# A change to a kernel

A Trainium2 kernel in raw Bass. Each change is traced through the code before it is run; then its result is given, and at the end why.

## The inputs

From the reference program:

~~~python
D_MODEL = 1024
BATCH = 1
SEQ = 1024
DEPTH = 1
DEC_BATCH = 8
DEC_SEQ = 4
PAST_LEN = 4096
PAGE_SIZE = 128
N_HEADS = 8
QK_NOPE = 64
QK_ROPE = 32
V_DIM = 64
Q_LORA = 384
KV_LORA = 256
CONV_DIM = 512
CONV_WIDTH = 31
D_FF = 2816
N_MEM = 256
MEM_HEADS = 4
MEM_HEAD_DIM = D_MODEL // MEM_HEADS
ROPE_BASE = 10000.0
EPS = 1e-6
QUERY_BLOCK = 128
NEG_INF = -1e30
ATTN_SCALE = (QK_NOPE + QK_ROPE) ** -0.5
MEM_SCALE = MEM_HEAD_DIM ** -0.5
D_IN = Q_LORA + KV_LORA + QK_ROPE + 2 * CONV_DIM
D_MIX = N_HEADS * V_DIM + CONV_DIM
kernel_name = 'hymba_mla_conformer_macaron_decoder_step'
~~~

The reference program's inputs, by name, type and shape:

~~~text
x_prompt: float32 [1, 1024, 1024]
x_sample: float32 [8, 4, 1024]
mem_prompt: float32 [1, 256, 1024]
cache_kv_latent: float32 [1, 320, 128, 256]
cache_k_rope: float32 [1, 320, 128, 32]
state_conv: float32 [1, 8, 30, 512]
cache_mem_k: float32 [1, 8, 256, 4, 256]
cache_mem_v: float32 [1, 8, 256, 4, 256]
page_table: int32 [8, 32]
ffn1_norm: float32 [1, 1024]
ffn1_w_gate: float32 [1, 1024, 2816]
ffn1_w_up: float32 [1, 1024, 2816]
ffn1_w_down: float32 [1, 2816, 1024]
mix_norm: float32 [1, 1024]
w_in: float32 [1, 1024, 1696]
q_norm: float32 [1, 384]
w_q_up: float32 [1, 384, 768]
kv_norm: float32 [1, 256]
w_k_up: float32 [1, 256, 8, 64]
w_v_up: float32 [1, 256, 8, 64]
conv_w: float32 [1, 31, 512]
conv_b: float32 [1, 512]
conv_ln_g: float32 [1, 512]
conv_ln_b: float32 [1, 512]
w_out: float32 [1, 1024, 1024]
cross_norm: float32 [1, 1024]
mem_norm: float32 [1, 1024]
w_cq: float32 [1, 1024, 1024]
w_mk: float32 [1, 1024, 1024]
w_mv: float32 [1, 1024, 1024]
w_co: float32 [1, 1024, 1024]
ffn2_norm: float32 [1, 1024]
ffn2_w_gate: float32 [1, 1024, 2816]
ffn2_w_up: float32 [1, 1024, 2816]
ffn2_w_down: float32 [1, 2816, 1024]
final_norm: float32 [1024]
~~~

## The kernel

This version passes the check below. Parts that the changes do not touch are left out, as marked.

~~~python
from contextlib import ExitStack
import numpy as np
import concourse.bass as bass
from concourse import mybir
F32 = mybir.dt.float32
F32R = mybir.dt.float32r
I32 = mybir.dt.int32
ALU = mybir.AluOpType
ACT = mybir.ActivationFunctionType
AX_X = mybir.AxisListType.X
P = 128
D_MODEL = 1024
SEQ = 1024
DEC_BATCH = 8
# ... lines 15 to 17 left out
N_HEADS = 8
# ... lines 19 to 21 left out
V_DIM = 64
Q_LORA = 384
KV_LORA = 256
CONV_DIM = 512
CONV_WIDTH = 31
D_FF = 2816
N_MEM = 256
# ... lines 29 to 34 left out
MEM_SCALE = MEM_HEAD_DIM ** -0.5
NS = DEC_BATCH * DEC_SEQ
T = SEQ + NS
NTT = 3
TT = T // NTT
KC = D_MODEL // P
QT = SEQ // P
# ... lines 42 to 49 left out
HALVES = N_PAGES // HALF_PAGES
UNITS = DEC_BATCH * HALVES
SLOTS = 5
US = PAST + SEQ + DEC_BATCH * (PAST + DEC_SEQ)
U_S0 = PAST + SEQ
# ... lines 55 to 64 stand in the diff
G_FFN1, G_MIX, G_CROSS, G_MEM, G_FFN2, G_FINAL = (8 * i for i in range(6))
G_Q = 48
G_KV = 51
G_CONVB = 53
G_LNG = 57
G_LNB = 61
N_G = 65
C_IDENT = 0
# ... lines 73 to 79 left out
C_ROW = C_FOLD + P
C_COS = -(-(C_ROW + 1) // 8) * 8
# ... lines 82 to 112 left out
        self.eng, self.sem, self.base, self.n, self.stack = eng, sem, 0, 0, []
# ... lines 114 to 125 left out
def hybrid_layer(nc, a, o):
    ctx = ExitStack()
    with ctx:
        base0 = -(-nc.sbuf_base // 32) * 32
        limit = nc.sbuf_usable_end
        def at(name, shape, off, dt=F32):
            size = 4
            for s in shape[1:]:
                size *= s
            assert off + size <= limit, (name, off, size, limit)
            return nc.alloc_sbuf_tensor_at(name, shape, dt, offset=off)
# ... lines 137 to 144 left out
        x_off = cur[0]
        x_res = put("x_res", [P, KC, T])
        raw_off = cur[0]
        w_raw = put("w_raw", [P, 2, 1024])
        w_hi = put("w_hi", [P, 2, 1024], F32R)
# ... lines 150 to 152 left out
        const_off = cur[0]
        const = put("const", [P, N_C])
        gains = put("gains", [P, N_G])
        conv_w = put("conv_w", [P, 4, CONV_WIDTH])
        epsc = put("epsc", [P, 1])
        rows = put("rows", [P, UNITS], I32)
        small_off = cur[0]
        small = put("small", [P, 64])
# ... lines 161 to 164 left out
        rest = cur[0]
        ident = const[:, C_IDENT:C_IDENT + P]
        ones = const[:, C_ONES:C_ONES + P]
        h_hi = at("h_hi", [P, KC, T], rest, F32R)
        h_lo = at("h_lo", [P, KC, T], rest + 4 * KC * T, F32R)
        h_end = rest + 8 * KC * T
# ... lines 171 to 175 left out
        vrows = at("vrows", [N_G, P], h_end + 8192)
        cwrows = at("cwrows", [CONV_WIDTH, CONV_DIM], h_end + 8192 + 512)
        y_out = at("y_out", [P, 2, D_MODEL], rest)
        def norm_tiles(tag, off):
            sz = 4 * TT
            return dict(sq=at("sq" + tag, [P, 4, TT], off), xn=at("xn" + tag, [P, 4, TT], off + 4 * sz),
                        rt=at("rt" + tag, [P, 2, TT], off + 8 * sz), rs=at("rs" + tag, [P, 2, TT], off + 10 * sz))
        def late_tiles(tag, squares, factors, sums, roots):
            return dict(sq=at("sq" + tag, [P, NTT, TT], squares), rs=at("rs" + tag, [P, NTT, TT], factors),
                        acc=at("acc" + tag, [P, NTT, TT], sums), rt=at("rt" + tag, [P, 2, TT], roots))
# ... lines 186 to 190 left out
        o_off = (limit - 4 * 9 * 512) // 32 * 32
        uy_off = o_off - 4 * 5 * US
        uy_off = uy_off // 32 * 32
        o_nat = at("o_nat", [P, QT + 1, N_HEADS * V_DIM], o_off)
        nt_mix = norm_tiles("_mix", o_off)
        uy = at("uy", [P, 5, US], uy_off)
# ... lines 197 to 223 left out
        kr_off = rest + SLOT
        c_off = [rest] + [kr_off + 8 * ROW_KEYS * QK_ROPE + n * SLOT for n in range(SLOTS - 1)]
        c_nat = [at("c_nat%d" % n, [P, ROW_KEYS, KV_LORA], off) for n, off in enumerate(c_off)]
        kr_nat = at("kr_nat", [P, 2, ROW_KEYS * QK_ROPE], kr_off)
        wk_raw = at("wk_raw", [P, 2, 1024], hi_off)[:, :, 512:1024]
        wk_t = at("wk_t", [QK_NOPE, N_HEADS, KV_LORA], c_off[4])
# ... lines 230 to 269 stand in the diff
        xq_s = at("xq_s", [P, KC, NS], xt_off + 4096)
        nt_cross = late_tiles("_cross", h_end, xt_off + 5120, h_end + 20 * TT, h_end + 12 * TT)
        ck = at("ck", [P, 2, 2, D_MODEL], rest)
        cv = at("cv", [P, 2, 2, D_MODEL], rest + 16384)
        ck_t = at("ck_t", [P, KC, N_MEM], rest + 32768)
        cs = at("cs", [NS, 2, MEM_HEADS * N_MEM], rest + 40960)
        cp_t = at("cp_t", [P, 8, NS], rest + 49152)
        ps = ctx.enter_context(nc.psum_tensor("ps", [P, 8, 512], F32))
        sems = {}
        def sem(name):
            if name not in sems:
                sems[name] = ctx.enter_context(nc.semaphore(name))
# ... lines 282 to 291 stand in the diff
        def product(pe, out, slot, c0, m, hi, lo, start, stop, first_of_unit=False):
            mm = pe.matmul(out, w_hi[:, slot, c0:c0 + m], hi, start=start, stop=False)
            if first_of_unit:
                mm.then_inc(w_used, 1)
            pe.matmul(out, w_hi[:, slot, c0:c0 + m], lo, start=False, stop=False)
            return pe.matmul(out, w_lo[:, slot, c0:c0 + m], hi, start=False, stop=stop)
        gains_in_d, pages_in, aux_landed, rows_done = (
# ... lines 299 to 307 left out
        kv_stored, cs_stored, mkv_stored = sem("kv_stored"), sem("cs_stored"), sem("mkv_stored")
# ... lines 309 to 317 left out
        x_moved, ropes_in, wq_split = sem("x_kept_and_back"), sem("ropes_in"), sem("wq_split")
        x_keep = nc.dram_tensor("x_keep", (P, KC * T), F32, kind="Internal").ap()
        (wkt_pe, wkt_act, ql_mm, ql_done, turned_pe, turned_act, turned_dve, sc_mm, mx_done, mx_mm, nmr_done, nmb_done,
         dexp_done, dpt_mm, dpt_act, dpt_dve, dsums, pv_done, ob_done, ot_mm, ol_done, cvs) = (
            sem(n) for n in ("wkt_pe", "wkt_act", "ql_mm", "ql_done", "keys_turned", "keys_taken_act", "keys_taken_dve",
# ... lines 323 to 334 stand in the diff
            sem(n) for n in ("ckt_pe", "ckt_act", "ckt_dve", "csc_mm", "cnm", "cexp", "cpn", "cpt_pe", "cpt_act",
                             "cpv_done", "cacc", "coh_pe", "coh_act", "coh_dve", "yt_pe", "y_act"))
        chain = sem("dve_chain")
        steps = Steps(nc.vector, chain)
        SETS = [(t, range(h0, h0 + n)) for t in range(QT) for n in [4 if t < 2 else 2 if t < 4 else 1]
                for h0 in range(0, N_HEADS, n)]
# ... lines 341 to 378 left out
        CONV_TOTAL = 4 * (CONV_WIDTH + 1)
        TURNS = 9
        ACT_TURNS = (0, 2, 3, 5, 6, 8)
        TURN_OF = [(0, 0), (0, 1), (0, 2), (0, 3), None, (1, 0), (1, 1), (1, 2), (1, 3)]
        def key_turn_taken(h, i):
            on_act = sum(x <= i for x in ACT_TURNS)
            if i in ACT_TURNS:
                return turned_act, len(ACT_TURNS) * h + on_act
            return turned_dve, (TURNS - len(ACT_TURNS)) * h + i + 1 - on_act
# ... lines 388 to 411 left out
            def split_all(self):
                return self.split_done(len(self.tiles) - 1)
# ... lines 414 to 441 left out
            def pe(self, pe):
                for tt, (c0, w) in enumerate(self.tiles):
                    if tt >= 2:
                        pe.wait_ge(self.s_rt, self.ot + tt - 1)
                    for k in range(self.n):
                        i = tt * self.n + k
                        pe.wait_ge(self.s_sq, self.of + i + 1)
                        pe.matmul(ps[:, 6 + tt % 2, 0:w], ones, self.nt["sq"][:, i % 4, 0:w],
                                  start=(k == 0), stop=(k == self.n - 1)).then_inc(self.s_ms, 1)
# ... lines 451 to 500 left out
            def split_all(self):
                return self.split_done(NTT - 1)
# ... lines 503 to 541 left out
            def root(self, act, tt):
                act.wait_ge(self.s_ms, self.of + KC * (tt + 1))
                if tt >= 2:
                    act.wait_ge(self.s_rs, self.ot + tt - 1)
                act.activation(self.nt["rt"][:, tt % 2, :], ps[:, 6 + tt % 2, 0:TT], ACT.Sqrt, bias=epsc[:, 0:1],
                               scale=1.0 / D_MODEL).then_inc(self.s_rt, 1)
            def recip(self, dve, tt):
                dve.wait_ge(self.s_rt, self.ot + tt + 1)
                dve.reciprocal(self.rs[:, tt, :], self.nt["rt"][:, tt % 2, :]).then_inc(self.s_rs, 1)
# ... lines 551 to 568 left out
            def act(self, act, ready, roots=True):
                for s, v in ready:
                    act.wait_ge(s, v)
                self.splits(lambda tt, k: self.high(act, tt, k), (lambda tt: self.root(act, tt)) if roots else None)
            def dve(self, dve, recips=True):
                self.splits(lambda tt, k: self.low(dve, tt, k), (lambda tt: self.recip(dve, tt)) if recips else None)
# ... lines 575 to 714 left out
        def linear_loads(sp, u0, w, kc, n_units, cols):
            wr = w.rearrange("(k p) f -> p k f", p=P)
            with sp.Fori(0, n_units // 2) as m:
                for s in range(2):
                    sp.wait_ge(w_split, u0 + 2 * m + s - 1)
                    sp.dma_start(w_raw[:, s, 0:kc * cols].rearrange("p (k f) -> p k f", k=kc),
                                 wr[:, :, bass.ds((2 * m + s) * cols, cols)]).then_inc(w_landed[s], 16)
        class Linear:
            mm_done, taken = sem("linear_mm"), sem("linear_taken")
# ... lines 724 to 726 left out
            def pe(self, pe):
                with pe.Fori(0, KC // 2) as m:
                    for s in range(2):
                        pe.wait_ge(w_split, self.u0 + 2 * m + s + 1)
                        for tt in range(NTT):
                            for ready, value in self.h_ready(tt):
                                pe.wait_ge(ready, value)
                            pe.wait_ge(self.taken, self.o + NTT * (2 * m + s) + tt + 1)
                            for k in range(KC):
                                mm = product(pe, ps[:, NTT * s + tt, 0:TT], s, k * P, P,
# ... lines 737 to 747 stand in the diff
                            x = x_res[:, bass.ds(2 * m + s, 1), tt * TT:(tt + 1) * TT]
                            dve.tensor_tensor(x, x, ps[:, NTT * s + tt:NTT * s + tt + 1, 0:TT],
# ... lines 750 to 755 stand in the diff
                        for tt in range(NTT):
                            act.wait_ge(self.taken, self.o + 2 * NTT + NTT * (2 * m + s) + tt + 1)
                            self.nxt.square(act, 2 * m + s, tt)
        ffn1_n, mix_n = LateNorm(G_FFN1, nt_ffn), LateNorm(G_MIX, nt_ffn)
        ffn1 = FFN(0, 0, ffn1_n, mix_n, a["ffn1_w_gate"][0], a["ffn1_w_up"][0], a["ffn1_w_down"][0], [])
        z_dve, z_mm, gate_rs = sem("z_dve"), sem("z_mm"), sem("conv_gate_scaled")
        kv_n = Norm(2, KV_LORA, G_KV, TILES, nt_mix, lambda k, c0, w: z[:, 3 + k, c0:c0 + w],
                    lambda k, c0, w: ckv_hi[:, k, c0:c0 + w], lambda k, c0, w: ckv_lo[:, k, c0:c0 + w],
                    inplace=lambda k, c0, w: z[:, 3 + k, c0:c0 + w], pool_low=True)
        q_n = Norm(3, Q_LORA, G_Q, TILES, nt_mix, lambda k, c0, w: z[:, k, c0:c0 + w],
                   lambda k, c0, w: cq_hi[:, k, c0:c0 + w], lambda k, c0, w: cq_lo[:, k, c0:c0 + w],
# ... lines 767 to 775 stand in the diff
        ffn2 = FFN(1, U_FFN2, ffn2_n, fin_n, a["ffn2_w_gate"][0], a["ffn2_w_up"][0], a["ffn2_w_down"][0],
                   [(w_co.taken, w_co.TOTAL)])
        TOK = [(t * P, P) for t in range(QT)] + [(SEQ, NS)]
# ... lines 779 to 781 left out
        def _(sp):
            sp.dma_start(const[:, :], a["const"]).then_inc(const_in, 16)
            for i, (c0, w) in enumerate(TOK):
                if i >= 2:
                    sp.wait_ge(xt_done, 2 * (i - 1))
                src = a["x_prompt"][0, c0:c0 + w, :] if i < QT else a["x_sample"].rearrange("b t d -> (b t) d")
# ... lines 788 to 836 left out
            sp.wait_ge(ropes_in, 16 * N_HEADS)
            for r in range(2):
                sp.wait_ge(rope_done, NTT * (r + 1))
                for n in range(4):
# ... lines 841 to 857 stand in the diff
                sp.dma_start(ck[:, b, :, :], a["cache_mem_k"][0, b].rearrange("(t p) h d -> p t (h d)", p=P)).then_inc(ck_landed[b], 16)
                sp.dma_start(cv[:, b, :, :], a["cache_mem_v"][0, b].rearrange("(t p) h d -> p t (h d)", p=P)).then_inc(cv_landed[b], 16)
            with sp.Fori(1, DEC_BATCH // 2) as i:
                for half in range(2):
                    sp.wait_ge(ckt_pe, 4 * (2 * i + half - 1))
                    sp.dma_start(ck[:, half, :, :], a["cache_mem_k"][0, bass.ds(2 * i + half, 1)].rearrange("a (t p) h d -> p (a t) (h d)", p=P)).then_inc(ck_landed[half], 16)
# ... lines 864 to 867 left out
            for i, (c0, w) in enumerate(TOK):
                sp.wait_ge(y_act, 2 * (i + 1))
                dst = o[0][0, c0:c0 + w, :] if i < QT else o[1].rearrange("b t d -> (b t) d")
# ... lines 871 to 877 left out
        def _(pool):
            pool.memset(epsc[:, :], EPS).then_inc(eps_in, 1)
            def split(m, s, first=False, w=1024):
                n = 2 * m + s
                pool.wait_ge(w_landed[s], 16 * (m + 1))
                if not first:
                    wait_apart(pool, w_used, n)
                pool.tensor_copy(w_hi[:, s, 0:w], w_raw[:, s, 0:w]).then_inc(w_hi_done, 1)
                low_part(m, s, w)
            def low_part(m, s, w=1024):
                pool.wait_ge(w_hi_done, 2 * m + s + 1)
                pool.tensor_tensor(w_lo[:, s, 0:w], w_raw[:, s, 0:w], w_hi[:, s, 0:w].bitcast(F32),
                                   ALU.subtract).then_inc(w_split, 1)
# ... lines 891 to 912 left out
            for h in range(UNITS):
# ... lines 914 to 919 left out
                elif h >= SLOTS:
                    pool.wait_ge(pv_done, h - SLOTS + 1)
                index = bass.IndirectOffsetOnAxis(ap=rows[:, h:h + 1], axis=0)
                pool.indirect_dma_start(c_nat[slot(h)[0]][:, :, :].rearrange("p k c -> p (k c)"), None, c_rows, index)\
                    .then_inc(c_in[slot(h)[0]], 16)
                if h >= 2:
# ... lines 926 to 938 stand in the diff
        def _(pe):
            pe.wait_ge(const_in, 16)
            for i, (c0, w) in enumerate(TOK):
                pe.wait_ge(x_landed[i % 2], 16 * (i // 2 + 1))
                for b, ev in ((0, xt_act), (1, xt_dve)):
                    if i >= 2:
                        pe.wait_ge(ev, i - 1)
                    for k in range(4):
                        f0 = (4 * b + k) * P
                        mm = pe.transpose(ps[:, 2 * (i % 2) + b, k * P:k * P + w], x_in[0:w, i % 2, f0:f0 + P],
# ... lines 949 to 959 stand in the diff
            with pe.Fori(0, 3) as m:
                for s in range(2):
                    pe.wait_ge(w_split, U_WIN + 2 * m + s + 1)
# ... lines 963 to 1224 left out
            mm.then_inc(ql_mm, 1)
            pe.wait_ge(ql_done, 7)
            for b in range(DEC_BATCH):
                out = ps[0:NS, 6, b * NS:(b + 1) * NS]
                pe.matmul(out, q_rows[:, 0, b, :], c_s[:, 0, :], start=True, stop=False)
                pe.matmul(out, q_rows[:, 1, b, :], c_s[:, 1, :], start=False, stop=False)
# ... lines 1231 to 1260 stand in the diff
                    pe.wait_ge(lmu, tt - 1)
                for k in range(4):
                    mm = pe.matmul(ps[:, 4 + tt % 2, 0:w], ones, uy[:, k, c0:c0 + w], start=(k == 0), stop=(k == 3))
                mm.then_inc(lm_mm, 1)
            def ln_variances(tt):
                c0, w = TILES[tt]
                if tt >= 2:
                    pe.wait_ge(lrt, tt - 1)
                for k in range(4):
# ... lines 1270 to 1309 stand in the diff
                for s in range(2):
                    pe.wait_ge(w_split, U_CQ + 2 * h + s + 1)
                    for tt in range(NTT):
                        pe.wait_ge(*cross_n.split_done(tt))
                        for k in range(KC):
                            mm = product(pe, ps[:, NTT * s + tt, 0:TT], s, k * P, P, h_hi[:, k, tt * TT:(tt + 1) * TT],
# ... lines 1316 to 1415 left out
        def _(act):
# ... lines 1417 to 1511 left out
            def d_exp(b, d):
# ... lines 1513 to 1516 left out
                if d < 2:
                    rows, out, src = P, p_soft[:, d * 512:(d + 1) * 512], ps[:, 4 + d, :]
                else:
                    rows, out, src = NS, p_soft[0:NS, 1024:1024 + NS], s_new[:, b, :]
                act.activation(out, src, ACT.Exp, bias=d_stat[0:rows, 1, b:b + 1], scale=1.0,
                               accum_out=d_sum[0:rows, b, d:d + 1]).then_inc(dexp_done, 1)
            def d_probs(b):
                act.wait_ge(dpt_mm, 3 * b + 2)
                if b:
# ... lines 1526 to 1531 stand in the diff
                    act.wait_ge(wkt_pe, 4)
                for i in ACT_TURNS:
                    if h < UNITS:
                        keys_taken(h, i)
                    if h % 2 == 0 and 2 <= h <= UNITS and i >= 5:
# ... lines 1537 to 1548 stand in the diff
                if tt >= 2:
                    act.wait_ge(lsub, 4 * (tt - 1))
                act.activation(ln_mu[:, tt % 2, 0:w], ps[:, 4 + tt % 2, 0:w], ACT.Copy, scale=1.0 / CONV_DIM).then_inc(lmu, 1)
                for k in range(4):
                    act.wait_ge(lsub, 4 * tt + k + 1)
                    if tt >= 1:
                        act.wait_ge(lv_mm, 4 * (tt - 1) + k + 1)
                    act.activation(ln_sq[:, k, 0:w], uy[:, k, c0:c0 + w], ACT.Square).then_inc(lsq, 1)
            def ln_root(tt):
                c0, w = TILES[tt]
                act.wait_ge(lv_mm, 4 * (tt + 1))
                if tt >= 2:
                    act.wait_ge(lsc, 5 * (tt - 1))
                act.activation(ln_rt[:, tt % 2, 0:w], ps[:, 6 + tt % 2, 0:w], ACT.Sqrt, bias=epsc[:, 0:1],
                               scale=1.0 / CONV_DIM).then_inc(lrt, 1)
            def ln_silus(tt):
# ... lines 1565 to 1616 stand in the diff
                    if t >= 2:
                        act.wait_ge(xt_pe, QT * h + t - 1)
                    act.activation(xp[:, t % 2, :], ps[:, t % 2, 0:N_MEM], ACT.Exp, bias=stat(1, t),
                                   scale=MEM_SCALE, accum_out=stat(2, t)).then_inc(xexp, 1)
# ... lines 1621 to 1675 left out
        def _(dve):
            ffn1_n.start(dve)
            for i, (c0, w) in enumerate(TOK):
                dve.wait_ge(xt_done, 2 * i + 2)
                dve.tensor_copy(x_res[:, 4:8, c0:c0 + w],
# ... lines 1681 to 1689 stand in the diff
            steps.mark(dve.memset(kr_s[:, :], 0.0))
            dve.wait_ge(gains_in, 2)
            ffn1.dve(dve)
            dve.nop().then_inc(z_dve, 2 * NTT)
            dve.nop().then_inc(u_mul, 4)
            dve.nop().then_inc(gate_rs, NTT)
# ... lines 1696 to 1878 left out
            for h in range(UNITS + 3):
# ... lines 1880 to 1885 left out
                for i in range(TURNS):
# ... lines 1887 to 1895 left out
                    if h % 2 == 1 and 3 <= h <= UNITS + 1:
                        b = (h - 3) // 2
                        if i == 1:
# ... lines 1899 to 1904 stand in the diff
                        dve.tensor_copy(q_rp[32 * j:32 * j + NS, :, j, :, :], ps[32 * j:32 * j + NS, 5, 0:N_HEADS * NS].rearrange(
                            "p (h b t) -> p b h t", h=N_HEADS, b=DEC_BATCH)).then_inc(ql_done, 1)
                    dve.wait_ge(ql_mm, 2)
                    for k in range(2):
                        dve.tensor_copy(q_lat[:, k, :, :, :], ps[:, 4, k * 256:(k + 1) * 256].rearrange(
                            "p (h b t) -> p b h t", h=N_HEADS, b=DEC_BATCH)).then_inc(ql_done, 1)
                    dve.wait_ge(ql_mm, 3)
                    steps.mark(dve.tensor_tensor(s_new[:, :, :], ps[0:NS, 6, 0:DEC_BATCH * NS].rearrange("p (b n) -> p b n", b=DEC_BATCH),
# ... lines 1913 to 1915 left out
                    steps.mark(dve.tensor_reduce(d_mx[0:NS, :, 2:3], s_new[:, :, :], AX_X, ALU.max))
                    steps.wait()
# ... lines 1918 to 1929 stand in the diff
                for k in range(4):
                    x = uy[:, k, c0:c0 + w]
                    dve.tensor_tensor(x, x, ln_mu[:, tt % 2, 0:w], ALU.subtract).then_inc(lsub, 1)
            def ln_scaled(tt):
                c0, w = TILES[tt]
                dve.wait_ge(lrt, tt + 1)
                dve.reciprocal(ln_rs[:, tt % 2, 0:w], ln_rt[:, tt % 2, 0:w]).then_inc(lsc, 1)
                dve.wait_ge(lsc, 5 * tt + 1)
                for k in range(4):
                    x = uy[:, k, c0:c0 + w]
                    dve.tensor_tensor(x, x, ln_rs[:, tt % 2, 0:w], ALU.mult).then_inc(lsc, 1)
            def ln_low(tt):
# ... lines 1942 to 1962 stand in the diff
                steps.enter(h, 2 * QT)
                for s in range(2):
                    for tt in range(NTT):
                        dve.wait_ge(xq_mm, 2 * NTT * h + NTT * s + tt + 1)
                        dve.tensor_tensor(xq_h[:, s, tt * TT:(tt + 1) * TT], ps[:, NTT * s + tt, 0:TT], cross_n.rs[:, tt, :],
                                          ALU.mult).then_inc(xq_dve, 1)
# ... lines 1969 to 2056 left out
def kernel(**inputs):
# ... lines 2058 to 2066 left out
    a["const"] = nc.dram_tensor("in_const", (P, N_C), F32, kind="ExternalInput").ap()
# ... lines 2068 to 2071 left out
~~~

## The check

Each version is built for the chip and then run in the instruction-level simulator with its race detector on. The run must end, and the outputs must be finite and agree with the reference within bounds. A version can fail by a data race, a semaphore race, a deadlock, NaN or inf, wrong values, a read of memory that it has not written, or a refusal by the build. The simulator fills memory that was never written with NaN and refuses most reads of bytes that still belong to an earlier tile.

## Change 1, to the kernel above

~~~diff
--- before.py
+++ after.py
@@ -55,10 +55,10 @@
 U_FFN = 2 * FF_CHUNKS + KC * FF_ROUNDS * len(FF_GROUPS)
 U_WIN = U_FFN
 U_KV = U_WIN + 14
-U_OUT = U_KV + 2
-U_MK = U_OUT + KC
-U_MV = U_MK + KC
-U_CQ = U_MV + KC
+U_MV = U_KV + 2
+U_MK = U_MV + KC
+U_OUT = U_MK + KC
+U_CQ = U_OUT + KC
 U_CO = U_CQ + KC
 U_FFN2 = U_CO + KC
 U_ALL = U_FFN2 + U_FFN
@@ -230,40 +230,37 @@
         wv_raw = at("wv_raw", [P, 2, N_HEADS * V_DIM], c_off[1])
         ql_off = c_off[SLOTS - 1] + SLOT
         q_lat = at("q_lat", [P, 2, DEC_BATCH, N_HEADS, DEC_SEQ], ql_off)
-        o_lat = at("o_lat", [P, 2, N_HEADS, NS], ql_off + 2048)
-        o_b = at("o_b", [P, KV_LORA], ql_off + 4096)
-        s_new = at("s_new", [NS, DEC_BATCH, NS], ql_off + 5120)
-        nm_row = at("nm_row", [1, 4, NS], ql_off + 6144)
-        m_row = at("m_row", [1, NS], ql_off + 6656)
-        p_new = at("p_new", [P, NS], ql_off + 6784)
-        d_mx = at("d_mx", [P, DEC_BATCH, 3], ql_off + 6912)
-        d_sum = at("d_sum", [P, DEC_BATCH, 3], ql_off + 7008)
-        d_stat = at("d_stat", [P, 4, DEC_BATCH], ql_off + 7104)
+        o_lat = at("o_lat", [P, 2, N_HEADS, NS], ql_off + 5184)
+        o_b = at("o_b", [P, KV_LORA], ql_off + 4160)
+        s_new = at("s_new", [NS, DEC_BATCH, NS], ql_off + 2048)
+        nm_row = at("nm_row", [1, 4, NS], ql_off + 3072)
+        m_row = at("m_row", [1, NS], ql_off + 3584)
+        p_new = at("p_new", [P, NS], ql_off + 3712)
+        d_mx = at("d_mx", [P, DEC_BATCH, 3], ql_off + 3840)
+        d_sum = at("d_sum", [P, DEC_BATCH, 3], ql_off + 3936)
+        d_stat = at("d_stat", [P, 4, DEC_BATCH], ql_off + 4032)
         assert ql_off + 7232 <= uy_off, (ql_off + 7232, uy_off)
         c_t = at("c_t", [P, 2, 4, 512], raw_off)
         kr_t = at("kr_t", [P, 512], raw_off + 16384)
         p_tr = at("p_tr", [P, 2, 512], raw_off + 18432)
         p_soft = at("p_soft", [P, T], const_off + 4 * C_COS)
         q_rp = at("q_rp", [P, DEC_BATCH, 4, N_HEADS, DEC_SEQ], const_off + 4 * C_SIN)
-        ln_off = h_end
-        ln_mu = at("ln_mu", [P, 2, TT], ln_off)
-        ln_sq = at("ln_sq", [P, 4, TT], ln_off + 8 * TT)
-        ln_rt = at("ln_rt", [P, 2, TT], ln_off + 24 * TT)
-        ln_rs = at("ln_rs", [P, 2, TT], ln_off + 32 * TT)
-        ln_y = at("ln_y", [P, 4, TT], ln_off + 40 * TT)
-        assert ln_off + 56 * TT <= uy_off
         mk_t = at("mk_t", [P, KC, N_MEM], h_end)
         mv_n = at("mv_n", [P, 2, D_MODEL], h_end + 8192)
+        ln_sq = at("ln_sq", [P, 4, TT], h_end + 16384)
+        assert h_end + 16384 + 16 * TT <= uy_off
+        ln_mu = at("ln_mu", [P, 2, TT], const_off + 4 * C_COS)
+        ln_rt = at("ln_rt", [P, 2, TT], const_off + 4 * C_COS + 8 * TT)
+        ln_rs = at("ln_rs", [P, 2, TT], const_off + 4 * C_COS + 16 * TT)
+        mem_in = at("mem_in", [P, 2, D_MODEL], x_off)
+        mv_t = at("mv_t", [P, KC, N_MEM], x_off)
+        mem_sq = at("mem_sq", [P, 2, D_MODEL], x_off + 8 * T)
+        mn_hi = at("mn_hi", [P, KC, N_MEM], x_off + 8 * T, F32R)
+        mn_lo = at("mn_lo", [P, KC, N_MEM], x_off + 8 * T + 8192, F32R)
+        mk_n = at("mk_n", [P, 2, D_MODEL], uy_off)
         xq_h = at("xq_h", [P, 2, T], h_end + 16384)
         xo_off = h_end + 16384 + 8 * T
         xo = at("xo", [P, QT + 1, D_MODEL], xo_off)
-        mem_in = at("mem_in", [P, 2, D_MODEL], xo_off)
-        mn_hi = at("mn_hi", [P, KC, N_MEM], rest, F32R)
-        mn_lo = at("mn_lo", [P, KC, N_MEM], rest + 8192, F32R)
-        mem_t = at("mem_t", [P, KC, N_MEM], rest + 16384)
-        mv_t = at("mv_t", [P, KC, N_MEM], rest + 24576)
-        mk_n = at("mk_n", [P, 2, D_MODEL], rest + 32768)
-        nt_x = norm_tiles("_x", xo_off + 8192)
         xt_off = xo_off + 4 * 9 * D_MODEL
         xp = at("xp", [P, 2, N_MEM], xt_off)
         xpt = at("xpt", [P, 2, 2, P], xt_off + 2048)
@@ -282,10 +279,10 @@
             return sems[name]
         w_landed = [sem("w_landed0"), sem("w_landed1")]
         w_hi_done, w_split, w_used = sem("w_hi_done"), sem("w_split"), sem("w_used")
-        const_in, setup_ps, gains_in = sem("const_in"), sem("setup_ps"), sem("gains_in")
+        const_in, gains_in = sem("const_in"), sem("gains_in")
         eps_in = sem("eps_in")
         x_landed = [sem("x_landed0"), sem("x_landed1")]
-        xt_done, xt_act, xt_dve = sem("xt_done"), sem("xt_act"), sem("xt_dve")
+        xt_done, xt_act, xt_dve = sem("xt_done_and_setup_ps"), sem("xt_act"), sem("xt_dve")
         def wait_apart(eng, s, value):
             eng.wait_ge(s, value)
             eng.nop(nofuse=True)
@@ -323,12 +320,12 @@
                              "scores_mm", "maxima", "maxima_turned_and_spread", "row_maxima", "biases", "dexp_done",
                              "dp_turned", "dp_taken_act", "dp_taken_dve", "dsums_and_recips", "dpv_done",
                              "o_scaled", "o_folded", "ol_done", "conv_steps"))
-        (vup_mm, vup_done, mixh_pe, mixh_act, mixh_dve, lm_mm, lmu, lsub, lsq, lv_mm, lrt, lsc, lsilu, lhi, ln_lo) = (
-            sem(n) for n in ("vup_mm", "vup_done", "mixh_pe", "mixh_act", "mixh_dve", "ln_mean_mm", "ln_mu", "ln_sub",
+        (vup_done, mixh_pe, mixh_act, mixh_dve, lm_mm, lmu, lsub, lsq, lv_mm, lrt, lsc, lsilu, lhi, ln_lo) = (
+            sem(n) for n in ("vup_done", "vup_mm_and_mixh_pe", "mixh_act", "mixh_dve", "ln_mean_mm", "ln_mu", "ln_sub",
                              "ln_sq", "ln_var_mm", "ln_rt", "ln_scaled", "ln_silu", "ln_hi", "ln_lo"))
-        (memt_pe, memt_act, mkv_mm, mkv_ev, mkvt_pe, mkvt_act, xq_mm, xq_dve, xqs_done, xs_mm, xnm, xexp, xt_pe,
+        (memt_pe, memt_act, memt_dve, mem_normed, x_back, mkv_mm, mkv_ev, mkvt_act, xq_mm, xq_dve, xqs_done, xs_mm, xnm, xexp, xt_pe,
          xt_ev, xpv, xo_done) = (
-            sem(n) for n in ("memt_pe", "memt_act", "mkv_mm", "mkv_ev", "mkvt_pe", "mkvt_act", "xq_mm",
+            sem(n) for n in ("memt_and_mkvt_pe", "memt_act", "memt_dve", "mem_normed", "x_back", "mkv_mm", "mkv_ev", "mkvt_act", "xq_mm",
                              "xq_dve", "xqs_done", "xs_mm", "xnm", "xexp", "xt_pe", "xt_ev", "xpv", "xo_done"))
         (ckt_pe, ckt_act, ckt_dve, csc_mm, cnm, cexp, cpn, cpt_pe, cpt_act, cpv_done, cacc, coh_pe, coh_act, coh_dve,
          yt_pe, y_act) = (
@@ -737,11 +734,11 @@
                                              h_hi[:, k, tt * TT:(tt + 1) * TT], h_lo[:, k, tt * TT:(tt + 1) * TT],
                                              k == 0, k == KC - 1, tt == 0 and k == 0)
                             mm.then_inc(self.mm_done, 1)
-            def dve(self, dve):
+            def dve(self, dve, rest_in=()):
                 self.nxt.start(dve)
                 if self.nth == 0:
                     dve.nop().then_inc(self.taken, 2 * NTT)
-                with dve.Fori(0, KC // 2) as m:
+                def added(m):
                     for s in range(2):
                         for tt in range(NTT):
                             dve.wait_ge(self.mm_done, self.o + NTT * (2 * m + s) + tt + 1)
@@ -750,6 +747,11 @@
                                               ALU.add).then_inc(self.taken, 1)
                         for tt in range(NTT):
                             self.nxt.add(dve, 2 * m + s, tt)
+                added(0)
+                for landed, value in rest_in:
+                    dve.wait_ge(landed, value)
+                with dve.Fori(1, KC // 2) as m:
+                    added(m)
             def act(self, act):
                 with act.Fori(0, KC // 2) as m:
                     for s in range(2):
@@ -767,9 +769,6 @@
                    inplace=lambda k, c0, w: z[:, k, c0:c0 + w], pool_low=True)
         cross_n = LateNorm(G_CROSS, nt_cross, split=False)
         w_out = Linear(0, U_OUT, lambda tt: [(mixh_dve, QT + 1), (ln_lo, 4 * (tt + 1))], cross_n)
-        mem_n = Norm(KC, D_MODEL, G_MEM, [(0, N_MEM)], nt_x, lambda k, c0, w: mem_t[:, k, c0:c0 + w],
-                     lambda k, c0, w: mn_hi[:, k, c0:c0 + w], lambda k, c0, w: mn_lo[:, k, c0:c0 + w],
-                     ready=[(memt_act, 4)])
         cross_n.splits_follow()
         ffn2_n, fin_n = LateNorm(G_FFN2, nt_ffn), LateNorm(G_FINAL, nt_ffn)
         w_co = Linear(1, U_CO, lambda tt: [(coh_dve, 2 * (QT + 1))], ffn2_n)
@@ -841,17 +840,14 @@
                     sp.dma_start(q_all[QK_NOPE:QK, 4 * r + n, :], qr_raw[n * QK_ROPE:(n + 1) * QK_ROPE, r, :]).then_inc(ropes_in, 16)
             sp.wait_ge(v_mm, QT)
             sp.dma_start(wk_raw, a["w_k_up"][0].rearrange("(k p) h d -> p k (h d)", p=P)).then_inc(aux_landed, 16)
-            sp.wait_ge(pv_done, UNITS // 2)
-            sp.dma_start(x_res[:, :, :].rearrange("p k t -> p (k t)"), x_keep).then_inc(x_moved, 16)
+            sp.wait_ge(ql_mm, 3)
+            sp.dma_start(mem_in[:, :, :], a["mem_prompt"][0].rearrange("(t p) d -> p t d", p=P)).then_inc(aux_landed, 16)
             sp.wait_ge(pv_done, UNITS - SLOTS + 1)
             sp.dma_start(wv_raw[:, :, :], a["w_v_up"][0].rearrange("(k p) h d -> p k (h d)", p=P)).then_inc(aux_landed, 16)
             sp.wait_ge(sc_mm, UNITS)
+            linear_loads(sp, U_MV, a["w_mv"][0], KC, KC, P)
+            linear_loads(sp, U_MK, a["w_mk"][0], KC, KC, P)
             linear_loads(sp, U_OUT, a["w_out"][0], KC, KC, P)
-            sp.wait_ge(ln_lo, NTT * 4)
-            sp.wait_ge(mixh_pe, QT + 1)
-            sp.dma_start(mem_in[:, :, :], a["mem_prompt"][0].rearrange("(t p) d -> p t d", p=P)).then_inc(aux_landed, 16)
-            linear_loads(sp, U_MK, a["w_mk"][0], KC, KC, P)
-            linear_loads(sp, U_MV, a["w_mv"][0], KC, KC, P)
             linear_loads(sp, U_CQ, a["w_cq"][0], KC, KC, P)
             sp.wait_ge(xq_mm, MEM_HEADS * 2 * NTT)
             for b in range(2):
@@ -926,13 +922,7 @@
                     pool.wait_ge(turned_pe, TURNS * (h - 2) + 5)
                 pool.indirect_dma_start(kr_nat[:, h % 2, :], None, kr_rows, index).then_inc(kr_in[h % 2], 16)
             pool.wait_ge(pv_done, UNITS)
-            with pool.Fori(U_OUT // 2, U_MK // 2 + 1) as m:
-                split(m, 0)
-                split(m, 1)
-            with pool.Fori(U_MK // 2 + 1, U_CQ // 2) as m:
-                low_part(m, 0)
-                low_part(m, 1)
-            with pool.Fori(U_CQ // 2, U_ALL // 2) as m:
+            with pool.Fori(U_MV // 2, U_ALL // 2) as m:
                 split(m, 0)
                 split(m, 1)
         @block.tensor
@@ -949,11 +939,11 @@
                                           ident[0:w, 0:w])
                     mm.then_inc(xt_done, 1)
             pe.wait_ge(gains_in_d, 16 * 12)
-            pe.transpose(ps[:, 7, 0:N_G], vrows[:, :], ident[0:N_G, 0:N_G]).then_inc(setup_ps, 1)
+            pe.transpose(ps[:, 7, 0:N_G], vrows[:, :], ident[0:N_G, 0:N_G]).then_inc(xt_done, 1)
             for k in range(4):
                 mm = pe.transpose(ps[:, 6, k * 32:k * 32 + CONV_WIDTH], cwrows[:, k * P:(k + 1) * P],
                                   ident[0:CONV_WIDTH, 0:CONV_WIDTH])
-            mm.then_inc(setup_ps, 1)
+            mm.then_inc(xt_done, 1)
             pe.wait_ge(gains_in, 2)
             ffn1.pe(pe)
             mix_n.sums(pe)
@@ -1231,30 +1221,24 @@
                 mm = pe.matmul(out, qr_rows[:, b, 0, :], kr_s[:, :], start=False, stop=True)
             mm.then_inc(ql_mm, 1)
             d_scores(0)
+            def mem_turned(i):
+                pe.wait_ge(mem_normed, 6)
+                for k in range(4):
+                    f0 = (4 * (i % 2) + k) * P
+                    mm = pe.transpose(ps[:, i, k * P:(k + 1) * P], mem_in[:, i // 2, f0:f0 + P], ident)
+                mm.then_inc(memt_pe, 1)
             for h in range(1, UNITS + 3):
+                if h == UNITS:
+                    pe.wait_ge(*key_turn_taken(UNITS - 1, TURNS - 1))
+                    pe.wait_ge(*key_turn_taken(UNITS - 1, TURNS - 2))
+                    for i in range(4):
+                        mem_turned(i)
                 for i in range(TURNS):
                     if h < UNITS:
                         keys_turned(h, i)
                     d_after(h, i)
                 if h < UNITS:
                     d_scores(h)
-            pe.wait_ge(aux_landed, 16 * 3)
-            pe.wait_ge(ol_done, 2 * DEC_BATCH)
-            for h in range(N_HEADS):
-                for k in range(2):
-                    mm = pe.matmul(ps[0:NS, 0, h * V_DIM:(h + 1) * V_DIM], o_lat[:, k, h, :],
-                                   wv_raw[:, k, h * V_DIM:(h + 1) * V_DIM], start=(k == 0), stop=(k == 1))
-            mm.then_inc(vup_mm, 1)
-            for i, (c0, w) in enumerate(TOK):
-                if i == QT:
-                    pe.wait_ge(vup_done, 1)
-                if i >= 2:
-                    pe.wait_ge(mixh_dve, i - 1)
-                for k in range(4):
-                    mm = pe.transpose(ps[:, 1 + i % 2, k * P:k * P + w], o_nat[0:w, i, k * P:(k + 1) * P],
-                                      ident[0:w, 0:w])
-                mm.then_inc(mixh_pe, 1)
-            pe.wait_ge(cvs, CONV_TOTAL)
             def ln_means(tt):
                 c0, w = TILES[tt]
                 if tt >= 2:
@@ -1270,40 +1254,72 @@
                     pe.wait_ge(lsq, 4 * tt + k + 1)
                     pe.matmul(ps[:, 6 + tt % 2, 0:w], ones, ln_sq[:, k, 0:w], start=(k == 0),
                               stop=(k == 3)).then_inc(lv_mm, 1)
+            def values_up():
+                pe.wait_ge(aux_landed, 16 * 4)
+                pe.wait_ge(memt_dve, 4 * 3)
+                pe.wait_ge(ol_done, 2 * DEC_BATCH)
+                for h in range(N_HEADS):
+                    for k in range(2):
+                        mm = pe.matmul(ps[0:NS, 1, h * V_DIM:(h + 1) * V_DIM], o_lat[:, k, h, :],
+                                       wv_raw[:, k, h * V_DIM:(h + 1) * V_DIM], start=(k == 0), stop=(k == 1))
+                mm.then_inc(mixh_pe, 1)
+            def heads_turned(i):
+                c0, w = TOK[i]
+                if i == 0:
+                    pe.wait_ge(vup_done, 1)
+                if i >= 2:
+                    pe.wait_ge(mixh_dve, i - 1)
+                for k in range(4):
+                    mm = pe.transpose(ps[:, 1 + i % 2, k * P:k * P + w], o_nat[0:w, i, k * P:(k + 1) * P],
+                                      ident[0:w, 0:w])
+                mm.then_inc(mixh_pe, 1)
+            def mem_product(u):
+                p, n = u // 2, u % 2
+                pe.wait_ge(w_split, U_MV + u + 1)
+                if p >= 2 and n == 0:
+                    pe.wait_ge(mkv_ev, p - 1)
+                for k in range(KC):
+                    mm = product(pe, ps[:, 3 * (p % 2), n * N_MEM:(n + 1) * N_MEM], n, k * P, P, mn_hi[:, k, :], mn_lo[:, k, :],
+                                 k == 0, k == KC - 1, k == 0)
+                if n:
+                    mm.then_inc(mkv_mm, 1)
+            def mem_back(i):
+                t, q = i // 2 % 2, i % 2
+                if i == 0:
+                    pe.wait_ge(mixh_dve, QT + 1)
+                if i >= 2:
+                    pe.wait_ge(mkvt_act, i - 1)
+                for k in range(4):
+                    mm = pe.transpose(ps[:, 1 + i % 2, k * P:(k + 1) * P], (mv_t, mk_t)[i // 4][:, 4 * q + k, t * P:(t + 1) * P], ident)
+                mm.then_inc(memt_pe, 1)
+            pe.wait_ge(cvs, CONV_TOTAL)
+            pe.wait_ge(dexp_done, 3 * DEC_BATCH)
             ln_means(0)
-            for tt in range(NTT):
-                if tt + 1 < NTT:
-                    ln_means(tt + 1)
-                ln_variances(tt)
+            ln_means(1)
+            values_up()
+            for i in range(QT + 1):
+                heads_turned(i)
+            pe.wait_ge(memt_dve, 4 * 4)
+            for u in range(4):
+                mem_product(u)
+            ln_variances(0)
+            mem_product(4)
+            mem_product(5)
+            ln_variances(1)
+            ln_means(2)
+            mem_product(6)
+            mem_product(7)
+            ln_variances(2)
+            pe.wait_ge(mkv_ev, 4)
+            for i in range(4):
+                mem_back(i)
+            for u in range(8, 16):
+                mem_product(u)
+            pe.wait_ge(mkv_ev, 8)
+            for i in range(4, 8):
+                mem_back(i)
             w_out.pe(pe)
             cross_n.sums(pe)
-            pe.wait_ge(w_out.taken, w_out.TOTAL)
-            pe.wait_ge(aux_landed, 16 * 4)
-            for t in range(2):
-                for q in range(2):
-                    for k in range(4):
-                        f0 = (4 * q + k) * P
-                        mm = pe.transpose(ps[:, 2 * t + q, k * P:(k + 1) * P], mem_in[:, t, f0:f0 + P], ident)
-                    mm.then_inc(memt_pe, 1)
-            mem_n.pe(pe)
-            pe.wait_ge(*mem_n.split_all())
-            with pe.Fori(0, KC) as m:
-                for s in range(2):
-                    pe.wait_ge(w_split, U_MK + 2 * m + s + 1)
-                    pe.wait_ge(mkv_ev, 2 * m + s + 1)
-                    for k in range(KC):
-                        mm = product(pe, ps[:, s, 0:N_MEM], s, k * P, P, mn_hi[:, k, :], mn_lo[:, k, :], k == 0,
-                                     k == KC - 1, k == 0)
-                    mm.then_inc(mkv_mm, 1)
-            pe.wait_ge(mkv_ev, 2 + 2 * KC)
-            for i in range(8):
-                src = (mk_t, mv_t)[i // 4]
-                t, q = i // 2 % 2, i % 2
-                if i >= 6:
-                    pe.wait_ge(mkvt_act, i - 5)
-                for k in range(4):
-                    mm = pe.transpose(ps[:, i % 6, k * P:(k + 1) * P], src[:, 4 * q + k, t * P:(t + 1) * P], ident)
-                mm.then_inc(mkvt_pe, 1)
             pe.wait_ge(mkvt_act, 8)
             with pe.Fori(0, MEM_HEADS) as h:
                 pe.wait_ge(xo_done, QT * (h + 1))
@@ -1526,6 +1542,13 @@
                     act.wait_ge(pv_done, 2 * b - 1)
                 act.activation(p_tr[:, 0, :], ps[:, 6, :], ACT.Copy).then_inc(dpt_act, 1)
             for h in range(UNITS + 3):
+                if h == 4:
+                    act.wait_ge(aux_landed, 16 * 3)
+                    for t in range(2):
+                        act.activation(mem_sq[:, t, :], mem_in[:, t, :], ACT.Square, accum_out=small[:, t:t + 1]).then_inc(mem_normed, 1)
+                    act.wait_ge(mem_normed, 2)
+                    act.activation(small[:, 2:4], small[:, 0:2], ACT.Sqrt, bias=epsc[:, 0:1],
+                                   scale=1.0 / D_MODEL).then_inc(mem_normed, 1)
                 if 1 <= h < UNITS:
                     act.wait_ge(sc_mm, h)
                 if h == 0:
@@ -1537,12 +1560,26 @@
                         d_exp(h // 2 - 1, {5: 0, 6: 1, 8: 2}[i])
                     if h % 2 == 1 and 3 <= h <= UNITS + 1 and i == 3:
                         d_probs((h - 3) // 2)
-            act.wait_ge(ol_done, 2 * DEC_BATCH)
-            for i, (c0, w) in enumerate(TOK):
-                act.wait_ge(mixh_pe, i + 1)
+            for i in range(4):
+                act.wait_ge(memt_pe, i + 1)
+                for k in range(4):
+                    f = 4 * (i % 2) + k
+                    act.activation(mn_hi[:, f, (i // 2) * P:(i // 2 + 1) * P], ps[:, i, k * P:(k + 1) * P], ACT.Copy,
+                                   scale=gains[:, G_MEM + f:G_MEM + f + 1]).then_inc(memt_act, 1)
+            def heads_high(i):
+                c0, w = TOK[i]
+                act.wait_ge(mixh_pe, i + 2)
                 act.activation(h_hi[:, 0:4, c0:c0 + w],
                                ps[:, 1 + i % 2, :].rearrange("p (k n) -> p k n", k=4)[:, :, 0:w],
                                ACT.Copy).then_inc(mixh_act, 1)
+            def mem_taken(p):
+                act.wait_ge(mkv_mm, p + 1)
+                act.activation((mv_t, mk_t)[p // 4][:, 2 * (p % 4):2 * (p % 4) + 2, :],
+                               ps[:, 3 * (p % 2), :].rearrange("p (u n) -> p u n", u=2), ACT.Copy).then_inc(mkv_ev, 1)
+            def mem_natural(i):
+                t, q = i // 2 % 2, i % 2
+                act.wait_ge(memt_pe, 5 + i)
+                act.activation((mv_n, mk_n)[i // 4][:, t, q * 512:(q + 1) * 512], ps[:, 1 + i % 2, :], ACT.Copy).then_inc(mkvt_act, 1)
             def ln_squares(tt):
                 c0, w = TILES[tt]
                 act.wait_ge(lm_mm, tt + 1)
@@ -1565,52 +1602,45 @@
                 c0, w = TILES[tt]
                 for k in range(4):
                     act.wait_ge(lsc, 5 * tt + k + 2)
-                    if tt >= 1:
-                        act.wait_ge(ln_lo, 4 * (tt - 1) + k + 1)
-                    act.activation(ln_y[:, k, 0:w], uy[:, k, c0:c0 + w], ACT.Silu, bias=gains[:, G_LNB + k:G_LNB + k + 1],
+                    x = uy[:, k, c0:c0 + w]
+                    act.activation(x, x, ACT.Silu, bias=gains[:, G_LNB + k:G_LNB + k + 1],
                                    scale=gains[:, G_LNG + k:G_LNG + k + 1]).then_inc(lsilu, 1)
                 for k in range(4):
                     act.wait_ge(lsilu, 4 * tt + k + 1)
-                    act.activation(h_hi[:, 4 + k, c0:c0 + w], ln_y[:, k, 0:w], ACT.Copy).then_inc(lhi, 1)
+                    act.activation(h_hi[:, 4 + k, c0:c0 + w], uy[:, k, c0:c0 + w], ACT.Copy).then_inc(lhi, 1)
+            act.wait_ge(pv_done, UNITS)
             ln_squares(0)
-            for tt in range(NTT):
-                ln_root(tt)
-                if tt + 1 < NTT:
-                    ln_squares(tt + 1)
-                ln_silus(tt)
-            w_out.act(act)
-            for tt in range(NTT):
-                cross_n.root(act, tt)
+            for i in range(QT + 1):
+                heads_high(i)
+            mem_taken(0)
+            ln_root(0)
+            ln_squares(1)
+            mem_taken(1)
+            ln_silus(0)
+            ln_root(1)
+            mem_taken(2)
+            ln_squares(2)
+            ln_silus(1)
+            mem_taken(3)
+            ln_root(2)
             for i in range(4):
-                act.wait_ge(memt_pe, i + 1)
-                act.activation(mem_t[:, 4 * (i % 2):4 * (i % 2) + 4, (i // 2) * P:(i // 2 + 1) * P],
-                               ps[:, i, :].rearrange("p (k n) -> p k n", k=4), ACT.Copy).then_inc(memt_act, 1)
-            mem_n.act(act)
-            act.nop().then_inc(mkv_ev, 2)
-            def mkv_unit(dst, u0, m, s, more):
-                act.wait_ge(mkv_mm, u0 + 2 * m + s + 1)
-                act.activation(dst[:, bass.ds(2 * m + s, 1), :], ps[:, s:s + 1, 0:N_MEM], ACT.Copy).then_inc(mkv_ev, 1)
-                if more:
-                    n = U_MK + u0 + 2 * m + s + 2
-                    act.wait_ge(w_landed[s], 16 * ((U_MK + u0) // 2 + m + 2))
-                    wait_apart(act, w_used, n)
-                    act.activation(w_hi[:, s, :], w_raw[:, s, :], ACT.Copy).then_inc(w_hi_done, 1)
-            with act.Fori(0, KC // 2) as m:
-                for s in range(2):
-                    mkv_unit(mk_t, 0, m, s, True)
-            with act.Fori(0, KC // 2 - 1) as m:
-                for s in range(2):
-                    mkv_unit(mv_t, KC, m, s, True)
-            for s in range(2):
-                mkv_unit(mv_t, KC, KC // 2 - 1, s, False)
-            for i in range(8):
-                act.wait_ge(mkvt_pe, i + 1)
-                t, q = i // 2 % 2, i % 2
-                act.activation((mk_n, mv_n)[i // 4][:, t, q * 512:(q + 1) * 512], ps[:, i % 6, :], ACT.Copy).then_inc(mkvt_act, 1)
+                mem_natural(i)
+            act.wait_ge(mkvt_act, 4)
+            x_flat, halfway = x_res[:, :, :].rearrange("p k t -> p (k t)"), 2 * T
+            act.dma_start(x_flat[:, 0:halfway], x_keep[:, 0:halfway]).then_inc(x_moved, 16)
+            act.dma_start(o[6][0, 0].rearrange("(t p) h d -> p t (h d)", p=P), mv_n[:, :, :]).then_inc(mkv_stored, 16)
+            ln_silus(2)
+            for p in range(4, 8):
+                mem_taken(p)
+            act.wait_ge(mkv_ev, 8)
+            act.dma_start(x_flat[:, halfway:], x_keep[:, halfway:]).then_inc(x_back, 16)
+            act.wait_ge(ln_lo, 4 * NTT)
+            for i in range(4, 8):
+                mem_natural(i)
             act.wait_ge(mkvt_act, 8)
             act.dma_start(o[5][0, 0].rearrange("(t p) h d -> p t (h d)", p=P), mk_n[:, :, :]).then_inc(mkv_stored, 16)
-            act.dma_start(o[6][0, 0].rearrange("(t p) h d -> p t (h d)", p=P), mv_n[:, :, :]).then_inc(mkv_stored, 16)
-            cross_n.act(act, [(w_out.taken, w_out.TOTAL), (mkvt_act, 8), (mkv_stored, 32)], roots=False)
+            w_out.act(act)
+            cross_n.act(act, [(w_out.taken, w_out.TOTAL)])
             with act.Fori(0, MEM_HEADS) as h:
                 def x_exps(t):
                     act.wait_ge(xnm, QT * h + t + 1)
@@ -1681,9 +1711,9 @@
                                 ps[:, 2 * (i % 2) + 1, :].rearrange("p (k n) -> p k n", k=4)[:, :, 0:w]).then_inc(xt_dve, 1)
                 if i in LAST_TOK:
                     ffn1_n.first_sums(dve, LAST_TOK.index(i))
-            dve.wait_ge(setup_ps, 1)
+            dve.wait_ge(xt_done, 2 * (QT + 1) + 1)
             dve.tensor_copy(gains[:, :], ps[:, 7, 0:N_G]).then_inc(gains_in, 1)
-            dve.wait_ge(setup_ps, 2)
+            dve.wait_ge(xt_done, 2 * (QT + 1) + 2)
             dve.tensor_copy(conv_w[:, :, :], ps[:, 6, 0:P].rearrange("p (k n) -> p k n", k=4)[:, :, 0:CONV_WIDTH])\
                .then_inc(gains_in, 1)
             steps.mark(dve.memset(c_snat[:, :], 0.0))
@@ -1899,6 +1929,13 @@
                             d_recips(b)
                         if i == 5:
                             d_probs(b)
+                if h == 5:
+                    dve.wait_ge(mem_normed, 3)
+                    dve.reciprocal(small[:, 4:6], small[:, 2:4]).then_inc(mem_normed, 1)
+                    dve.wait_ge(mem_normed, 4)
+                    for t in range(2):
+                        dve.tensor_scalar(mem_in[:, t, :], mem_in[:, t, :], small[:, 4 + t:5 + t], None,
+                                          ALU.mult).then_inc(mem_normed, 1)
                 if h == 0:
                     dve.wait_ge(ql_mm, 1)
                     for j in range(4):
@@ -1918,12 +1955,13 @@
                 if h < UNITS + 1:
                     conv_steps(2 if h == UNITS else 1)
             conv_steps(CONV_TOTAL)
-            dve.wait_ge(vup_mm, 1)
-            dve.tensor_copy(o_nat[0:NS, QT, :], ps[0:NS, 0, :]).then_inc(vup_done, 1)
-            for i, (c0, w) in enumerate(TOK):
-                dve.wait_ge(mixh_act, i + 1)
-                dve.tensor_tensor(h_lo[:, 0:4, c0:c0 + w], ps[:, 1 + i % 2, :].rearrange("p (k n) -> p k n", k=4)[:, :, 0:w],
-                                  h_hi[:, 0:4, c0:c0 + w].bitcast(F32), ALU.subtract).then_inc(mixh_dve, 1)
+            for i in range(4):
+                dve.wait_ge(memt_act, 4 * (i + 1))
+                for k in range(4):
+                    f, cols = 4 * (i % 2) + k, slice((i // 2) * P, (i // 2 + 1) * P)
+                    dve.scalar_tensor_tensor(out=mn_lo[:, f, cols], in0=ps[:, i, k * P:(k + 1) * P],
+                                             scalar=gains[:, G_MEM + f:G_MEM + f + 1], in1=mn_hi[:, f, cols].bitcast(F32),
+                                             op0=ALU.mult, op1=ALU.subtract).then_inc(memt_dve, 1)
             def ln_centred(tt):
                 c0, w = TILES[tt]
                 dve.wait_ge(lmu, tt + 1)
@@ -1942,21 +1980,24 @@
                 c0, w = TILES[tt]
                 for k in range(4):
                     dve.wait_ge(lhi, 4 * tt + k + 1)
-                    dve.tensor_tensor(h_lo[:, 4 + k, c0:c0 + w], ln_y[:, k, 0:w], h_hi[:, 4 + k, c0:c0 + w].bitcast(F32),
+                    dve.tensor_tensor(h_lo[:, 4 + k, c0:c0 + w], uy[:, k, c0:c0 + w], h_hi[:, 4 + k, c0:c0 + w].bitcast(F32),
                                       ALU.subtract).then_inc(ln_lo, 1)
             ln_centred(0)
+            dve.wait_ge(mixh_pe, 1)
+            dve.tensor_copy(o_nat[0:NS, QT, :], ps[0:NS, 1, :]).then_inc(vup_done, 1)
+            for i, (c0, w) in enumerate(TOK):
+                dve.wait_ge(mixh_act, i + 1)
+                dve.tensor_tensor(h_lo[:, 0:4, c0:c0 + w], ps[:, 1 + i % 2, :].rearrange("p (k n) -> p k n", k=4)[:, :, 0:w],
+                                  h_hi[:, 0:4, c0:c0 + w].bitcast(F32), ALU.subtract).then_inc(mixh_dve, 1)
             for tt in range(NTT):
                 ln_scaled(tt)
                 if tt + 1 < NTT:
                     ln_centred(tt + 1)
                 ln_low(tt)
             dve.wait_ge(x_moved, 32)
-            w_out.dve(dve)
-            for tt in range(NTT):
-                cross_n.recip(dve, tt)
-            mem_n.dve(dve)
+            w_out.dve(dve, [(x_back, 16)])
             dve.nop().then_inc(xo_done, QT)
-            cross_n.dve(dve, recips=False)
+            cross_n.dve(dve)
             dve.nop().then_inc(cacc, 2)
             steps.mark(dve.memset(xo[0:NS, QT, :], 0.0))
             with dve.Fori(0, MEM_HEADS) as h:
~~~

### Trace

1. Hunks in order.
   - Weight unit indices become U_MV, U_MK, U_OUT, U_CQ.
   - Decode scratch after q_lat is rearranged. ln_* moves to h_end+16384 and into const. ln_y, mem_t and nt_x go. mem_in, mv_t, mn_hi and mn_lo move onto x_res, where mem_sq is new, and mk_n moves to uy_off.
   - setup_ps merges into xt_done, vup_mm into mixh_pe, and mkvt_pe into memt_pe. memt_dve, mem_normed and x_back are new.
   - Linear.dve splits off m=0 and takes rest_in. mem_n is dropped.
   - SP loads mem_in after ql_mm 3 and streams MV, MK, OUT, CQ. Pool splits all those units.
   - PE interleaves the memory products with the layer norm (banks 0 to 7) and runs them before w_out.
   - ACT and DVE follow the same order. ACT issues the x_res restore in two parts and both stores. `(mkvt_act, 8), (mkv_stored, 32)` leave cross_n.act.

2. Unit order. The old sequence U_OUT, U_MK, U_MV, U_CQ becomes MV, MK, OUT, CQ, eight units each, so U_CQ is unchanged. SP calls linear_loads in that order, PE runs mem_product u=0..15 against `U_MV + u + 1`, then w_out. Pool covers `U_MV // 2` to `U_ALL // 2`. Before, ACT did the high part for some units; that block is removed together with Pool's low_part loop. Counts agree.

3. Merged xt_done. SP waits at most 2*(i-1). The nine tokens give 18, then 19 and 20 for the set-up transposes; DVE waits 2*9+1 and 2*9+2. These increments all come from PE in program order, so no other increment can stand in.

4. aux_landed. mem_in is now the third load (48) and wv_raw the fourth (64). Could wv_raw's increments meet ACT's wait for 48? wv_raw needs pv_done 12, and that needs ACT's later exponentials, issued after its h == 4 wait. Not possible.

5. Do the norm of memory rows and its steps count right? ACT squares give mem_normed 1, 2; after the wait for 2, Sqrt gives 3. DVE waits 3, its reciprocal gives 4, waits 4, and two tensor_scalar give 6. PE waits 6 in mem_turned. mem_sq and mn_hi share bytes, but mn_hi is written after memt_pe, which lies behind 6. The operands are SBUF tensors and [P,1] scalars, legal for those engines.

6. x region in bytes: T=1056, so 8*T = 8448. mem_in and mv_t occupy 0..8192, mn_hi 8448..16640, mn_lo 16640..24832. The first restore covers 2*T floats = 8448 bytes, issued after `mkvt_act, 4`, when mv_t has been turned. The second covers the rest, issued after mkv_ev 8, when mn_hi and mn_lo have been read. DVE takes added(0), chunks 0 and 1, after x_moved 32, and chunks 2 on after x_back 16. The overlay holds.

7. Decode scratch: s_new 2048..3072, nm_row ..3584, m_row ..3712, p_new ..3840, d_mx ..3936, d_sum ..4032, d_stat ..4160, o_b ..5184, o_lat ..7232. Nothing overlaps. ln_sq takes 16*352 = 5632 bytes from h_end+16384. If SLOT is 16384, that ends at ql_off+3584, the start of m_row. ACT writes it after `act.wait_ge(pv_done, UNITS)`, when q_lat, s_new and nm_row are spent.

8. PSUM. mem_turned writes banks 0 to 3 after the last ACT and DVE key turns are taken. Bank placement of key turns and of d_after is left out. values_up uses bank 1 after memt_dve 12, so banks 0, 1 and 2 have been read. ln_means takes 4 and 5 after dexp_done 24; ln_variances takes 6 and 7 after ol_done 16. mem_product uses 0 and 3 after memt_dve 16. The third pair waits mkv_ev 1, the fourth mkv_ev 2. mem_back uses 1 and 2 after mixh_dve 9. These banks are guarded.

9. mixh_pe: values_up gives 1, heads_turned(i) gives i+2; DVE waits 1, ACT waits i+2. memt_pe: four from mem_turned, then 5+i from mem_back. Both agree. For deadlock: ACT order mem_taken(3), ln_root(2), mem_natural 0..3 matches PE's order of products 6 and 7, ln_variances(2), mem_back 0..3. No cycle appears.

10. What lives at h_end once memory products come before w_out? mk_t is `h_end`, 8192 bytes; mv_n is `h_end + 8192`, 8192 bytes. The unchanged line reads `nt_cross = late_tiles("_cross", h_end, xt_off + 5120, h_end + 20 * TT, h_end + 12 * TT)`. So the squares take h_end+0..4224, the roots 4224..7040, the sums 7040..11264. They cover nearly all of mk_t and the first 3072 bytes of mv_n. Formerly w_out, the cross roots and the reciprocals all finished before mk_t was filled. Now mk_t and mv_n are filled first.

11. Follow the first access. ACT issues `act.dma_start(o[6]..., mv_n[:, :, :]).then_inc(mkv_stored, 16)` right after the first restore. DVE passes `dve.wait_ge(x_moved, 32)`, then w_out.dve runs nxt.start and `self.nxt.add(dve, 2 * m + s, tt)`, which keeps sums in acc, bytes 7040..11264, inside mv_n. Does any wait tie that to mkv_stored? x_moved counts a different DMA. The Trainium skill's page on DMA states that one queue does not order DMA completions; only the completion semaphore does. The wait for mkv_stored 32 sat in cross_n.act and has gone, and even there it would come after w_out. So the store's read of mv_n and DVE's write of acc are unordered. The bodies of start and add are left out, but acc is the sum tile they exist for.

12. w_out.act's squares also overwrite mk_t, after the products and mem_back. Cross attention then lacks intact keys and values: the reads are in left-out lines, but mk_t and mv_n have no later writer. That would give wrong values even without the race.

13. mk_n at uy_off: xo starts at h_end+24832, and ql_off+7232 must lie at or below uy_off, so xo's rows probably cover mk_n. Its store is likewise awaited by no printed line before xo is written. A second possible race of the same kind.

14. Weighing: the counts, the banks and the x overlay hold. The cross norm's scratch lies on mk_t and mv_n, while the mv_n store is still unordered against it. That race is met in w_out, before the spoiled keys can reach an output. The forecast is a data race, with wrong values behind it.

Verdict before the run: it fails with a data race (chance of passing: 4 in 100).

### Result

The version failed with a data race.

~~~text
RaceCondition: Single-core race (core 0)
WRITE(acc_cross_148) without proper synchronization with prior op READ(mv_n_130) that updates mkv_stored to 16, but this WRITE only waited on mkv_stored >= 0. The prior op is SDMA packets on HWDGE queue of Activation (qActDynamicHW) engines 0,1,2,3,4,5,6,7,8,9,10,11,12,13,14,15 (#15 on engine 0).
Prior Instruction I-10484 : ACT DMACopy out=[dt.float32@out_6_set:[[1024, 128], [131072, 2], [1, 1024]]] in=[dt.float32@mv_n_130_set:[[2048, 128], [1024, 2], [1, 1024]]] queue=qActDynamicHW mode=Copy oob_is_err=True cce_op=AluOpType.bypass single_packet=False ant_dge_precooked=True  update:S[mkv_stored]+=16
Current Instruction I-13385 : DVE Memset wait:S[x_kept_and_back]>=32 out=[dt.float32@acc_cross_148_set:[[1056, 128], [1, 1056]]] mode=Const constant=0  update:S[dve_chain]++1
~~~

## Trying a fix

Steps 10 and 11 found this fault. The write of acc_cross_148 is the DVE Memset I-13385, which waited on x_kept_and_back 32. The unawaited read is the ACT store I-10484 of mv_n_130, which raises mkv_stored to 16. Step 12's clobbered keys share that cause, and step 13's store and the reads of banks 1 and 2 need waits.

~~~diff
--- before.py
+++ after.py
@@ -266,5 +266,5 @@
         xpt = at("xpt", [P, 2, 2, P], xt_off + 2048)
         xq_s = at("xq_s", [P, KC, NS], xt_off + 4096)
-        nt_cross = late_tiles("_cross", h_end, xt_off + 5120, h_end + 20 * TT, h_end + 12 * TT)
+        nt_cross = late_tiles("_cross", h_end + 16384 + 12 * TT, xt_off + 5120, h_end + 16384, const_off + 4 * C_COS + 8 * TT)
         ck = at("ck", [P, 2, 2, D_MODEL], rest)
         cv = at("cv", [P, 2, 2, D_MODEL], rest + 16384)
@@ -1319,7 +1319,7 @@
             for i in range(4, 8):
                 mem_back(i)
+            pe.wait_ge(mkvt_act, 8)
             w_out.pe(pe)
             cross_n.sums(pe)
-            pe.wait_ge(mkvt_act, 8)
             with pe.Fori(0, MEM_HEADS) as h:
                 pe.wait_ge(xo_done, QT * (h + 1))
@@ -1641,5 +1641,5 @@
             act.dma_start(o[5][0, 0].rearrange("(t p) h d -> p t (h d)", p=P), mk_n[:, :, :]).then_inc(mkv_stored, 16)
             w_out.act(act)
-            cross_n.act(act, [(w_out.taken, w_out.TOTAL)])
+            cross_n.act(act, [(w_out.taken, w_out.TOTAL), (mkv_stored, 32)])
             with act.Fori(0, MEM_HEADS) as h:
                 def x_exps(t):
~~~

Sums and squares fill exactly the 8448 bytes of xq_h, and the roots take ln_rt's spent bytes, so mk_t and mv_n survive. Waiting for mkv_stored 32 precedes xo, and mkvt_act 8 now precedes w_out's writes to banks 1 and 2. ACT reaches those evacuations without w_out, so no cycle appears. The risk lies in left-out LateNorm and decode lines and in another overlay that the first race hid. Chance of passing: 66 in 100.

The patched version passed the check.

The pass bears out the new scratch places together with the waits, though no hunk was tested alone and nothing was run on a chip. It cures the fault and keeps the memory products ahead of w_out. Two waits are wider than needed: mkv_stored 32 holds all of cross_n.act where, on the printed lines and with the overlap that step 13 guessed, only xo's first write over `mk_n` needs it, and mkvt_act 8 holds unit 0's bank 0 product too. That nothing else uses the root bytes then rests on left-out lines.

## Why change 1 failed

The rule is in the message, and the Trainium skill's page on DMA agrees: a DMA's full completion count shows that it is done with its source. DVE waited for no such count of the store, and the restore that x_moved 32 counts was issued before the store, so it shows nothing of the store's read. Before the change the same scratch was harmless: w_out and the cross roots and reciprocals were done before `mk_t` and `mv_n` were filled, and cross_n.act waited for both stores.

A chip run could also give wrong values: the store may read zeros, and on any schedule the scratch destroys `mk_t` and part of `mv_n` before attention (not run).

The trace in hindsight. The forecast was right. Steps 10 and 11 decided it.

Step 10, "They cover nearly all of mk_t": the scratch runs from 0 to 11264 and covers all 8192 bytes. Steps 11 and 12 also miss that the sums take the last 1152 bytes of mk_t: DVE may clear them before ACT has filled mk_t or PE has turned it, since x_moved 32 orders neither (not run).

Step 8, "These banks are guarded": not against w_out. PE enters it having waited for mkvt_act 6, while ACT may still be reading banks 1 and 2 for mem_back 6 and 7. The patched version waits for mkvt_act 8 there; no run showed this race. Step 14 repeats the error where it says that the banks hold.

Step 12's overwritten keys, which lean on left-out reads, cannot arise from this scratch in the patched version. Step 13's likely mk_n race, whose overlap was a guess, is closed there by the wait for mkv_stored 32, provided that DVE's left-out waits in cross_n.dve put its xo writes after ACT's wait. Step 7 assumed SLOT. Steps 8 and 11 rested partly on left-out lines.

To carry over. When a phase is moved ahead of another, list each buffer it now fills early and compare its byte range with the scratch of the phase it overtook, then look for what orders the new write after each read and write of those bytes; for an engine's write over a store's source a wait, direct or through another engine, on the store's completion semaphore serves. Do the same for PSUM banks at the new boundary.
